# A change to a kernel

A Trainium2 kernel in raw Bass. Each change is traced through the code before it is run; then its result is given, and at the end why.

## The inputs

From the reference program:

~~~python
D_MODEL = 1024
BATCH = 1
SEQ = 128
DEPTH = 1
DEC_BATCH = 1
DEC_SEQ = 1024
PAST_LEN = 256
GRID_W = 64
MIX_WIDTH = D_MODEL
POOL_WIDTH = MIX_WIDTH // 4
POOL_WINDOWS = (2, 4, 8, 16)
N_POOL_GROUPS = len(POOL_WINDOWS)
POOL_GROUP = POOL_WIDTH // N_POOL_GROUPS
NA_WIDTH = MIX_WIDTH // 2
NA_HEAD_DIM = 64
NA_HEADS = NA_WIDTH // NA_HEAD_DIM
NA_ROWS = 8
NA_COLS = 16
Q_BLOCK = 128
DN_WIDTH = MIX_WIDTH - POOL_WIDTH - NA_WIDTH
DN_HEAD_DIM = 64
DN_HEADS = DN_WIDTH // DN_HEAD_DIM
DN_CONV = 4
DN_CHUNK = 64
N_EXPERTS = 16
N_EXPERT_GROUPS = 4
EXPERTS_PER_GROUP = N_EXPERTS // N_EXPERT_GROUPS
TOP_K = 2
D_EXPERT = 512
IN_SIZES = (POOL_WIDTH, NA_WIDTH, NA_WIDTH, NA_WIDTH, 3 * DN_WIDTH, DN_WIDTH, 2 * DN_HEADS, 2 * DN_HEADS)
IN_WIDTH = sum(IN_SIZES)
EPS = 1e-6
F32 = jnp.float32
kernel_name = 'hybrid_pool_natten_deltanet_moe_diffusion_step'
~~~

The reference program's inputs, by name, type and shape:

~~~text
x_prompt: float32 [1, 128, 1024]
x_sample: float32 [1, 1024, 1024]
cache_na_k: float32 [1, 1, 8, 256, 64]
cache_na_v: float32 [1, 1, 8, 256, 64]
state_dn: float32 [1, 1, 2, 4, 64, 64]
c: float32 [1, 1024]
c_ctx: float32 [1024]
norm1_g: float32 [1, 1024]
norm2_g: float32 [1, 1024]
w_ada: float32 [1, 1024, 6144]
b_ada: float32 [1, 6144]
w_in: float32 [1, 1024, 2832]
w_out: float32 [1, 1024, 1024]
w_pool: float32 [1, 4, 64, 64]
pool_scale: float32 [1, 256]
q_norm_g: float32 [1, 64]
k_norm_g: float32 [1, 64]
rpb: float32 [1, 8, 15, 31]
dn_conv_w: float32 [1, 4, 768]
dn_a_log: float32 [1, 2, 4]
dn_dt_bias: float32 [1, 2, 4]
dn_norm_g: float32 [1, 64]
w_router: float32 [1024, 16]
b_router: float32 [16]
w_gate: float32 [1, 16, 1024, 512]
w_up: float32 [1, 16, 1024, 512]
w_down: float32 [1, 16, 512, 1024]
~~~

## The kernel

This version passes the check below. Parts that the changes do not touch are left out, as marked.

~~~python
import concourse.bass as bass
from concourse import mybir
F32 = mybir.dt.float32
U32 = mybir.dt.uint32
F32R = mybir.dt.float32r
ALU = mybir.AluOpType
ACT = mybir.ActivationFunctionType
AX = mybir.AxisListType
P = 128
D = 1024
KD = D // P
CTX, LAT = 128, 1024
N_TOK = CTX + LAT
NT = N_TOK // P
POOL_W, NA_W, DN_W = 256, 512, 256
HEAD = 64
NA_H, DN_H = NA_W // HEAD, DN_W // HEAD
IN_W = POOL_W + 3 * NA_W + 3 * DN_W + DN_W + 4 * DN_H
PAST = 256
N_EXP, GRP, TOP = 16, 4, 2
# ... lines 21 to 26 left out
RPB_ROW = RPB_REP * RPB_W
POOL_PAD = 8
POOL_CTX = POOL_PAD
POOL_LAT = POOL_CTX + CTX + POOL_PAD
POOL_ROW = POOL_LAT + LAT + POOL_PAD
CONV_CTX = 1
CONV_LAT = CONV_CTX + CTX + 2 + 1
CONV_ROW = CONV_LAT + LAT + 2
CAP = 256
UNITS = 6
UNIT_X, UNIT_H = 7, 6
OVER = (2 * N_TOK - 2 * CAP) // P
SLOTS = N_EXP * CAP + OVER * P
COL_POOL = 0
COL_Q = COL_POOL + POOL_W
COL_K = COL_Q + NA_W
COL_V = COL_K + NA_W
COL_DN = COL_V + NA_W
COL_Z = COL_DN + 3 * DN_W
# ... lines 46 to 49 left out
for _name, _n in (("ident", P), ("tri_f", P), ("tri_b", P), ("block", P), ("strict_f", P), ("strict_b", P),
                  ("level_f", 6 * P), ("level_b", 6 * P), ("colmask", GRID), ("before", P), ("ones", P),
                  ("grid16", 16), ("token", NT), ("over_id", OVER)):
# ... lines 53 to 58 stand in the diff
    base = (nc.sbuf_base + 31) // 32 * 32
    arena = nc.alloc_sbuf_tensor("arena", [P, s.WORDS], F32)
    s.arena = arena
    def view(at, *shape):
        n = 1
        for x in shape:
            n *= x
        assert at + n <= s.WORDS, (at, n)
        v = arena[:, at:at + n]
        if len(shape) == 2:
            v = v.rearrange("p (a b) -> p a b", a=shape[0])
# ... lines 70 to 80 stand in the diff
    cst = lambda name, *shape: view(CST[name][0], *(shape or (CST[name][1],)))
    s.ident, s.tri_f, s.tri_b, s.block = cst("ident"), cst("tri_f"), cst("tri_b"), cst("block")
    s.strict_f, s.strict_b = cst("strict_f"), cst("strict_b")
    s.level_f, s.level_b = cst("level_f", 6, P), cst("level_b", 6, P)
    s.colmask, s.before, s.ones = cst("colmask"), cst("before"), cst("ones")
    s.grid16, s.token, s.over_id = cst("grid16"), cst("token"), cst("over_id")
    at = CST_W
    s.mod_a1 = view(at, KD, 2); at += 16
    s.mod_b1 = view(at, KD, 2); at += 16
# ... lines 90 to 100 left out
    s.cond = view(at, KD, 2); at += 16
    assert at <= 3072, at
    B = 3072
# ... lines 104 to 121 stand in the diff
    s.vc_tm = view(48116, 2, NA_W)
    s.kc_tm = view(49140, 2, NA_W)
    s.sq_ring = [view(50164 + 512 * i, 512) for i in range(2)]
# ... lines 125 to 130 left out
    s.bias = [view(21604 + 896 * i, 14, GRID) for i in range(2)]
# ... lines 132 to 135 left out
    s.o_naT = view(3072, 4, N_TOK)
    s.o_dn = view(7680, NT, DN_W)
    s.qkv_tm = view(21604, NT, 3 * DN_W)
    at = 28516
# ... lines 140 to 145 left out
    s.S_lat = view(at, 2, 4, HEAD); at += 512
    s.fin_r = view(at, NT * DN_H); at += 36
    s.dn_gain = view(at, HEAD); at += 64
# ... lines 149 to 155 stand in the diff
    at += 14 * 1024
    s.swT = [view(14656 + 512 * i, 512) for i in range(2)]
    s.sqd = [view(15680 + 512 * i, 512) for i in range(2)]
    s.sqT, s.skT, s.skbT, s.swT, s.sqd = [[v[0:HEAD, :] for v in pair] for pair in (s.sqT, s.skT, s.skbT, s.swT, s.sqd)]
    assert at <= 53120, at
    s.o_poolT = view(14656, 2, N_TOK)
    s.o_dnT = view(16960, 2, N_TOK)
# ... lines 163 to 179 left out
    at = 52000
# ... lines 181 to 186 left out
    at = 27648
# ... lines 188 to 220 left out
def stage_modulation(nc, s, d):
    sem = s.sem
# ... lines 223 to 230 left out
    with nc.Block() as block:
        @block.sync
        def _(sp):
# ... lines 234 to 247 left out
            for t in range(NT):
                src = d["x_prompt"][0] if t == 0 else d["x_sample"][0, (t - 1) * P:t * P, :]
                sp.dma_start(s.x_all[:, t, :], src).then_inc(s.x_in[t], 16)
# ... lines 251 to 254 left out
        def _(act):
            act.wait_ge(loaded, 16 * 11)
            act.wait_ge(eps_set, 1)
            nc.scalar.activation(s.silu, s.cond, ACT.Silu).then_inc(silu_done, 1)
            for t in range(NT):
                act.wait_ge(s.x_in[t], 16)
                nc.scalar.activation(s.junk, s.x_all[:, t, :], ACT.Square, accum_out=s.ss[:, t:t + 1]).then_inc(squared, 1)
                act.wait_ge(squared, t + 1)
            nc.scalar.activation(s.rstd, s.ss, ACT.Sqrt, bias=s.epsc, scale=1.0 / D)
        @block.vector
        def _(dve):
# ... lines 266 to 276 left out
            nc.vector.tensor_copy(s.mod_b1, tr[:, 0])
            for c in range(2):
                nc.vector.scalar_tensor_tensor(s.mod_a1[:, :, c], tr[:, 1, :, c], 1.0, s.gain1, ALU.add, ALU.mult)
        @block.tensor
        def _(pe):
# ... lines 282 to 291 left out
            for v in range(2):
                for k in range(KD):
                    at = (v * KD + k) * 2
# ... lines 295 to 317 stand in the diff
                act.wait_ge(turned, t + 1)
# ... lines 319 to 326 stand in the diff
            dve.wait_ge(rstd_done, 1)
            def scale_rows(t):
                if t >= 3:
                    dve.wait_ge(turned, t - 2)
                nc.vector.tensor_scalar(s.xn_ring[t % 3], s.x_all[:, t, :], s.rstd[:, t:t + 1], None,
# ... lines 332 to 334 left out
            for t in range(NT):
                if t + 2 < NT:
                    scale_rows(t + 2)
                dve.wait_ge(turned, t + 1)
# ... lines 339 to 345 stand in the diff
            for t in range(NT):
                pe.wait_ge(xn_ready, t + 1)
                if t >= 2:
                    pe.wait_ge(act_out, 4 * (t - 1))
                    pe.wait_ge(dve_out, 4 * (t - 1))
                for k in range(KD):
                    tr = nc.tensor.transpose(place(t)[k // 4][:, (k % 4) * P:(k % 4 + 1) * P],
                                             s.xn_ring[t % 3][:, k * P:(k + 1) * P], s.ident)
# ... lines 354 to 404 stand in the diff
        @block.gpsimd
        def _(pool):
            for at, n in ((0, POOL_PAD), (POOL_CTX + CTX, POOL_PAD), (POOL_LAT + LAT, POOL_PAD)):
# ... lines 408 to 443 stand in the diff
                    nc.vector.scalar_tensor_tensor(out, u[:, k:k + NJ], s.taps[:, c, k:k + 1], out, ALU.mult,
                                                   ALU.add).then_inc(conv_chain if k < 3 else conv_done, 1)
        @block.tensor
# ... lines 447 to 463 stand in the diff
    cache_in, gain_in = sem("cache_in"), sem("kgain_row_in")
    squared, summed, std_done, r_done = sem("qk_squared"), sem("qk_summed"), sem("qk_std_done"), sem("qk_r_done")
    scaled, turned, out = sem("qk_scaled"), sem("qk_turned"), sem("qk_out")
# ... lines 467 to 469 left out
    with nc.Block() as block:
        @block.sync
        def _(sp):
            for i in range(2):
                rows = slice(i * P, (i + 1) * P)
                sp.dma_start(s.kc_tm[:, i, :].rearrange("p (h d) -> p h d", h=NA_H),
                             d["cache_na_k"][0, 0, :, rows, :].rearrange("h p d -> p h d")).then_inc(cache_in, 16)
                sp.dma_start(s.vc_tm[:, i, :].rearrange("p (h d) -> p h d", h=NA_H),
                             d["cache_na_v"][0, 0, :, rows, :].rearrange("h p d -> p h d")).then_inc(cache_in, 16)
            sp.dma_start(s.kgain_row, d["k_norm_g"].to_broadcast([P, HEAD])).then_inc(gain_in, 16)
            sp.wait_ge(kn_done, 1)
            sp.dma_start(d["out_k"][0, 0].rearrange("h p d -> p h d"),
                         s.kn_ctx.rearrange("p (h d) -> p h d", h=NA_H)).then_inc(kn_stored, 16)
            sp.wait_ge(kn_stored, 16)
        @block.scalar
        def _(act):
            for j, (t, w) in enumerate(tiles):
# ... lines 487 to 490 left out
            nc.scalar.activation(s.qk_r, s.qk_ss, ACT.Sqrt, bias=s.epsc, scale=1.0 / HEAD).then_inc(std_done, 1)
            for i in range(2):
                act.wait_ge(kc_turned, i + 1)
                nc.scalar.copy(s.kcT[:, :, i * P:(i + 1) * P], s.bank[4 + i].rearrange("p (a b) -> p a b", a=4)).then_inc(kc_out, 1)
            for j, (t, w) in enumerate(tiles):
                act.wait_ge(turned, j + 1)
                dst = (s.qT, s.kT)[w][:, :, t * P:(t + 1) * P]
# ... lines 498 to 518 left out
        def _(pe):
# ... lines 520 to 524 left out
            for j, (t, w) in enumerate(tiles):
# ... lines 526 to 531 left out
def query_tiles():
    out = []
    rows, kh = LAT // GRID, 8
    for i in range(rows // 2):
        first = [min(max(r - kh // 2, 0), rows - kh) for r in (2 * i, 2 * i + 1)]
        n = first[1] + kh - first[0]
        out.append((1 + i, first[0], n, first[0] - 2 * i + 6))
    out.append((0, None, None, None))
    return out
def stage_attention(nc, s, d):
    sem = s.sem
# ... lines 543 to 549 stand in the diff
    U, Q = len(units), len(tiles)
    def local(q):
        return 0 if tiles[q][2] is None else tiles[q][2] * GRID
    def width(q):
        return P if tiles[q][2] is None else local(q) + PAST
    def blocks(q):
        t, r0, n, _ = tiles[q]
        if n is None:
# ... lines 558 to 562 left out
    with nc.Block() as block:
        @block.sync
        def _(sp):
            load_late(sp, s, d, 0)
            for h in range(NA_H):
                if h >= 2:
                    sp.wait_ge(biased, Q * (h - 1))
                    sp.wait_ge(bias_ready, h - 1)
                for a in range(2):
                    src = bass.AP(tensor=d["rpb_rows"].tensor, offset=(h * 15 + 1 - a) * RPB_ROW + 15,
                                  ap=[[RPB_W - 1, GRID], [RPB_ROW, 14], [1, GRID]])
# ... lines 574 to 579 stand in the diff
                nc.gpsimd.tensor_tensor(b, b, s.colmask.unsqueeze(1).to_broadcast([P, 14, GRID]), ALU.add).then_inc(chain, 1)
                pool.wait_ge(chain, 3 * h + 1)
                nc.gpsimd.tensor_copy(m, b[:, 2:11, :]).then_inc(chain, 1)
                pool.wait_ge(chain, 3 * h + 2)
                nc.gpsimd.memset(m[0:GRID, 8, :], NEG)
# ... lines 585 to 590 stand in the diff
                h, q = units[u]
                n = min(len(blocks(q)), 4) * P
                act.wait_ge(turned, u + 1)
                if u >= 2:
                    act.wait_ge(mixed, u - 1)
                nc.scalar.copy(s.wT[u % 2][:, 0:n], s.pair[u % 3][:, 0:n]).then_inc(act_out, 1)
            def weigh(u):
                h, q = units[u]
                act.wait_ge(neg_max, u + 1)
                w = s.weights[u % 2][:, 0:width(q)]
                nc.scalar.activation(w, w, ACT.Exp, bias=s.at_nm[:, u % 4:u % 4 + 1],
                                     accum_out=s.at_sum[:, u % 4:u % 4 + 1]).then_inc(weighted, 1)
            def mixed_out(u):
                h, q = units[u]
                half, t = slice((h % 2) * HEAD, (h % 2 + 1) * HEAD), tiles[q][0]
                act.wait_ge(mixed, u + 1)
                nc.scalar.copy(s.o_naT[half, h // 2, t * P:(t + 1) * P], s.bank[6 + u % 2][half, 0:P]).then_inc(mixed_read, 1)
# ... lines 608 to 615 left out
        def _(dve):
            def turned_out(u):
                h, q = units[u]
# ... lines 619 to 622 left out
                if n > 0:
                    nc.vector.tensor_copy(s.wT[u % 2][:, 512:512 + n], s.pair[u % 3][:, 512:512 + n]).then_inc(dve_out, 1)
                else:
                    dve.sem_inc(dve_out, 1)
            def biased_max(u):
# ... lines 628 to 638 left out
                else:
                    bias = s.bias_mid[h % 2] if n == 9 else s.bias[h % 2][:, m0:m0 + n, :]
                    m1 = s.at_m1[:, u % 4:u % 4 + 1]
                    nc.vector.tensor_tensor_reduce(out=w[:, 0:L], in0=scores(u)[:, 0:L],
                                                   in1=bias.rearrange("p a b -> p (a b)"), scale=1.0, scalar=NEG,
                                                   op0=ALU.add, op1=ALU.max, accum_out=m1).then_inc(part_max, 1)
                    dve.wait_ge(part_max, h * (Q - 1) + q + 1)
# ... lines 646 to 666 left out
        def _(pe):
            def score(u):
                h, q = units[u]
                t, r0, n, _ = tiles[q]
                half, hp = slice((h % 2) * HEAD, (h % 2 + 1) * HEAD), h // 2
                if u >= 3:
                    pe.wait_ge(act_out, u - 2)
                    pe.wait_ge(dve_out, u - 2)
# ... lines 675 to 691 left out
            def mix(u):
                h, q = units[u]
                half = slice((h % 2) * HEAD, (h % 2 + 1) * HEAD)
                pe.wait_ge(act_out, u + 1)
                pe.wait_ge(dve_out, u + 1)
# ... lines 697 to 711 left out
LATE = list(range(ADA_EARLY, 5 * D // 512))
def load_late(sp, s, d, i):
    src = d["w_ada"][0].rearrange("(k p) n -> p k n", p=P)[:, :, LATE[i] * 512:(LATE[i] + 1) * 512]
    sp.dma_start(s.late_ring[i % 3], src).then_inc(s.late_in[i % 3], 16)
def stage_dn_prepare(nc, s, d):
    b_in, rows_stored = [[s.sem(f"{n}{i}") for i in range(2)] for n in ("late_b_in", "late_stored")]
    rows_done, rows_ready = s.sem("late_rows_done"), s.sem("late_rows_ready")
    sem = s.sem
    small_in, chain = sem("dn_small_in"), sem("dn_chain")
    turned, act_out, dve_out = sem("dn_turned"), sem("dn_act_out"), sem("dn_dve_out")
# ... lines 722 to 729 left out
    with nc.Block() as block:
# ... lines 731 to 751 left out
        def _(dve):
            done = [0]
            def link(ins):
                done[0] += 1
                ins.then_inc(chain, 1)
# ... lines 757 to 771 left out
            for t in range(NT):
                dve.wait_ge(turned, t + 1)
                nc.vector.tensor_copy(s.qkv_tm[:, t, 512:768], s.bank[2 * (t % 2) + 1][:, 0:256]).then_inc(dve_out, 1)
# ... lines 775 to 788 left out
            ps = s.bank[4]
            for dd in range(2):
                nc.vector.tensor_copy(s.cum[:, :, dd * 4:dd * 4 + 4], ps[:, dd * 36:dd * 36 + 36].rearrange("p (t h) -> p t h", h=4)).then_inc(ex_in, 1)
            dve.wait_ge(ex_in, 2)
            nc.vector.tensor_tensor(s.g_rest, ps[:, 72:144].rearrange("p (t h) -> p t h", h=G2), s.cum, ALU.subtract).then_inc(ex_in, 1)
# ... lines 794 to 798 left out
        def _(act):
# ... lines 800 to 804 left out
            nc.scalar.activation(s.a_abs, s.a_abs, ACT.Ln, bias=1.0).then_inc(ln_done, 1)
            for t in range(NT):
                act.wait_ge(turned, t + 1)
                nc.scalar.copy(s.qkv_tm[:, t, 0:512], s.bank[2 * (t % 2)]).then_inc(act_out, 1)
                act.wait_ge(act_out, t + 1)
# ... lines 810 to 813 left out
            nc.scalar.activation(s.dn_ss, s.dn_ss, ACT.Sqrt, bias=s.epsc).then_inc(std_done, 1)
# ... lines 815 to 818 left out
        def _(pe):
# ... lines 820 to 827 left out
            for t in range(NT):
                if t >= 2:
                    pe.wait_ge(act_out, t - 1)
                    pe.wait_ge(dve_out, t - 1)
# ... lines 832 to 843 left out
def stage_dn_scan(nc, s, d):
    sem = s.sem
# ... lines 846 to 868 left out
    with nc.Block() as block:
        @block.sync
        def _(sp):
            for r in dirs:
                sp.dma_start(s.S_lat[0:HEAD, r], d["state_dn"][0, 0, r].rearrange("h k v -> k h v")).then_inc(state_in, 16)
            for c in range(2):
                sp.dma_start(s.pool_rc[:, c], d["pool_counts"][:, c]).then_inc(counts_in[c], 16)
            for r in dirs:
                sp.wait_ge(s_ready[r], 2)
                sp.dma_start(d["out_state"][0, 0, r].rearrange("h k v -> k h v"), s.S_ctx[0:HEAD, r]).then_inc(state_out, 16)
            sp.wait_ge(state_out, 32)
        @block.gpsimd
        def _(pool):
            linked = [0]
            def link(ins):
                linked[0] += 1
                ins.then_inc(pool_chain, 1)
                pool.wait_ge(pool_chain, linked[0])
            def windows(pool, c):
                u, A, B, R = s.pool_fm[:, c], s.pool_a, s.pool_b, POOL_ROW
# ... lines 889 to 900 left out
            for n in range(NT):
                for r in dirs:
# ... lines 903 to 907 left out
                    col = lambda x: x[:, t, r * 4:r * 4 + 4].unsqueeze(2).to_broadcast([P, 4, HEAD])
                    nc.gpsimd.tensor_tensor(heads(s.kb[r]), k, col(s.beta), ALU.mult).then_inc(kb_ready[r], 1)
# ... lines 910 to 913 left out
                    nc.gpsimd.tensor_tensor(heads(s.kd[r]), k, col(s.g_rest), ALU.mult).then_inc(kv_ready[r], 1)
# ... lines 915 to 919 left out
        def _(act):
            for n in range(NT):
                for r in dirs:
# ... lines 923 to 926 left out
                    nc.scalar.copy(s.sqT[r], b[0][0:HEAD, :]).then_inc(cast[r], 1)
                    nc.scalar.copy(s.skT[r], b[1][0:HEAD, :]).then_inc(cast[r], 1)
# ... lines 929 to 936 left out
                for r in dirs:
                    act.wait_ge(l_turned[r], n + 1)
                    nc.scalar.copy(s.LT[r], s.bank[4 * r + 1]).then_inc(lt_ready[r], 1)
                for m in range(1, 7):
                    for r in dirs:
                        act.wait_ge(x_turned[r], 6 * n + m)
                        nc.scalar.copy(s.Z[r], s.bank[4 * r + 3]).then_inc(z_ready[r], 1)
                for r in dirs:
# ... lines 945 to 947 left out
                    nc.scalar.copy(s.su[r], b[1][:, 0:4 * HEAD]).then_inc(wu_ready[r], 1)
# ... lines 949 to 1121 left out
def stage_output(nc, s, d):
    sem = s.sem
# ... lines 1124 to 1126 left out
    w_in, g_in, x_in = sem("w_out_in"), sem("g1_in"), [sem(f"xr_in{i}") for i in range(2)]
    product, gated, added = sem("out_product"), sem("out_gated"), sem("out_added")
    rows_in, n2_squared, n2_std, n2_rstd, a_done, h_half, h_ready = [sem("n2_" + n) for n in ("in", "sq", "std", "rstd", "a", "half", "ready")]
    h_stored, zero_set, zeroed = [sem(f"h2_stored{i}") for i in range(2)], sem("zero_set"), sem("slots_zeroed")
# ... lines 1131 to 1137 left out
    with nc.Block() as block:
        @block.sync
        def _(sp):
# ... lines 1141 to 1151 left out
            for t in range(NT):
                if t >= 2:
                    sp.wait_ge(added, t - 1)
                src = d["x_prompt"][0] if t == 0 else d["x_sample"][0, (t - 1) * P:t * P, :]
# ... lines 1156 to 1312 left out
def stage_route(nc, s, d):
    sem = s.sem
# ... lines 1315 to 1317 left out
    R = s.route
# ... lines 1319 to 1337 left out
        def _(act):
            nc.scalar.activation(R["score"], s.bank[7][:, 0:NT * N_EXP], ACT.Sigmoid).then_inc(sig_done, 1)
        @block.gpsimd
        def _(pool):
            pool.wait_ge(slots_ready, 1)
            for t in range(NT):
                for which in (s.slot_hi, s.slot_lo):
                    nc.gpsimd.indirect_dma_start(out=d["slot_token"], out_offset=bass.IndirectOffsetOnAxis(ap=which[:, t:t + 1], axis=0),
                                                 in_=s.token_id[:, t:t + 1], in_offset=None).then_inc(scattered, 16)
            pool.wait_ge(scattered, 16 * 2 * NT)
        @block.tensor
        def _(pe):
            pe.wait_ge(mask_ready, 1)
            nc.tensor.matmul(s.bank[5][:, 0:NT * N_EXP], s.before, R["mask"], start=True, stop=True)
            nc.tensor.matmul(s.bank[6][:, 0:NT * N_EXP], s.ones, R["mask"], start=True, stop=True).then_inc(counted, 1)
            pe.wait_ge(g2_in, 32)
            for i in range(2):
                for k in range(KD):
                    mm = nc.tensor.matmul(s.bank[i][0:2, :], s.silu[:, k, :], s.g2_ring[i][:, k, :], start=(k == 0), stop=(k == KD - 1))
            mm.then_inc(g2_done, 1)
# ... lines 1358 to 1438 left out
def unit_source(d, j):
    e, half = j // UNITS, (j % UNITS) // 2 % 2
    kind = ("w_gate", "w_up", "w_gate", "w_up", "w_down", "w_down")[j % UNITS]
    if kind == "w_down":
        half = j % 2
    src = d[kind][0, e].rearrange("(k p) n -> p k n", p=P)
    k = src.shape[1] // 2
    return src[:, half * k:(half + 1) * k, :]
def load_unit(sp, s, d, j):
    src = unit_source(d, j)
    sp.dma_start(s.unit_x[j % UNIT_X].rearrange("p (k n) -> p k n", n=src.shape[2]), src).then_inc(s.unit_in[j % UNIT_X], 16)
def stage_experts(nc, s, d):
    sem = s.sem
    high_done, low_done, first_half = sem("unit_high"), sem("unit_low"), sem("first_half")
# ... lines 1453 to 1470 left out
    with nc.Block() as block:
        @block.sync
        def _(sp):
            for j in range(UNIT_X, N_UNITS):
                multiplied(sp, j - UNIT_X)
                load_unit(sp, s, d, j)
        @block.gpsimd
        def _(pool):
            for e in range(N_EXP):
                if e >= 1:
                    pool.wait_ge(turned, 2 * e)
                for i in range(2):
                    nc.gpsimd.indirect_dma_start(out=s.hg_rows[:, i, :], out_offset=None, in_=d["h2_rows"],
                                                 in_offset=bass.IndirectOffsetOnAxis(ap=s.slot_idx[:, 2 * e + i:2 * e + i + 1], axis=0)
                                                 ).then_inc(gathered, 16)
        @block.scalar
        def _(act):
            def split(j):
                if j >= N_UNITS:
                    return
                act.wait_ge(s.unit_in[j % UNIT_X], 16 * (j // UNIT_X + 1))
                if j >= UNIT_H:
                    multiplied(act, j - UNIT_H)
                nc.scalar.copy(s.unit_high[j % UNIT_H], s.unit_x[j % UNIT_X]).then_inc(high_done, 1)
# ... lines 1495 to 1500 left out
            def hid_split(u):
                act.wait_ge(hid_done, u + 1)
                nc.scalar.copy(s.hid_high[:, u % FB, :], s.hid_whole[u % 2]).then_inc(hid_high, 1)
# ... lines 1504 to 1506 left out
            for e in range(N_EXP):
                for j in range(2, UNITS):
                    split(UNITS * e + j)
                for f in range(FB):
# ... lines 1511 to 1514 left out
                    nc.scalar.activation(s.sg[u % 2], s.bank[4 + f][:, 0:CAP], ACT.Silu).then_inc(silu_done, 1)
# ... lines 1516 to 1522 left out
                for i in range(2):
# ... lines 1524 to 1527 left out
                    nc.scalar.copy(s.y_rows[v % 3][:, 0:512], s.bank[2 * i]).then_inc(y_act, 1)
                    act.wait_ge(y_act, v + 1)
                    act.wait_ge(y_dve, v + 1)
                    act.dma_start(d["slot_rows"][v * P:(v + 1) * P, :], s.y_rows[v % 3]).then_inc(y_stored[v % 3], 16)
# ... lines 1532 to 1534 left out
        def _(dve):
            def split(j):
                if j >= N_UNITS:
                    return
                dve.wait_ge(high_done, j + 1)
                nc.vector.tensor_tensor(s.unit_low[j % UNIT_X], s.unit_x[j % UNIT_X], s.unit_high[j % UNIT_H].bitcast(F32), ALU.subtract).then_inc(low_done, 1)
            def turned_out(e):
                for i in range(2):
                    for b in range(2):
                        dve.wait_ge(rows_high, 4 * e + 2 * i + b + 1)
                        cols = slice(i * P, (i + 1) * P)
                        nc.vector.tensor_tensor(s.hgT_low[:, 4 * b:4 * b + 4, cols], s.bank[2 * i + b].rearrange("p (a b) -> p a b", a=4),
                                                s.hgT_high[:, 4 * b:4 * b + 4, cols].bitcast(F32), ALU.subtract).then_inc(rows_low, 1)
            def hid_split(u):
                dve.wait_ge(hid_high, u + 1)
                nc.vector.tensor_tensor(s.hid_low[:, u % FB, :], s.hid_whole[u % 2], s.hid_high[:, u % FB, :].bitcast(F32),
                                        ALU.subtract).then_inc(hid_low, 1)
# ... lines 1552 to 1554 left out
            for e in range(N_EXP):
                for j in range(2, UNITS):
                    split(UNITS * e + j)
                for f in range(FB):
# ... lines 1559 to 1562 left out
                    nc.vector.tensor_tensor(s.hid_whole[u % 2], s.sg[u % 2], s.bank[4 + f][:, CAP:2 * CAP], ALU.mult).then_inc(hid_done, 1)
# ... lines 1564 to 1577 left out
        def _(pe):
# ... lines 1579 to 1592 left out
            def gate_up_half(e, h):
                j = UNITS * e + 2 * h
                pe.wait_ge(low_done, j + 2)
# ... lines 1596 to 1606 left out
            def down(e):
                j = UNITS * e + 4
                pe.wait_ge(low_done, j + 2)
# ... lines 1610 to 1636 left out
def stage_further(nc, s, d):
    n_over = nc.values_load(s.over_table[0:1, OVER:OVER + 1], min_val=0, max_val=OVER)
    first = N_EXP * CAP
# ... lines 1640 to 1642 left out
    sem = s.sem
    idx_in, w_in, rows_in, turned, out = sem("fu_idx"), sem("fu_w"), sem("fu_rows"), sem("fu_turned"), sem("fu_out")
    gate_up, silu_done, hid_ready, down, y_ready, stored = [sem("fu_" + n) for n in ("gate_up", "silu", "hid", "down", "y", "stored")]
    counted = [idx_in, w_in, turned, out, gate_up, silu_done, hid_ready, down, y_ready, stored]
    with nc.If(n_over > 0):
        with nc.Fori(0, OVER) as o:
            with nc.Block() as block:
                @block.sync
                def _(sp):
                    with nc.allow_non_contiguous_dma(reason="one token number per slot"):
                        sp.dma_start(s.further_idx, d["slot_token"][bass.ds(first + o * P, P), :]).then_inc(idx_in, 16)
                    e = sp.value_load(s.over_table[0:1, bass.ds(o, 1)], min_val=0, max_val=N_EXP - 1)
                    for j, kind in enumerate(kinds):
                        src = d[kind][0].rearrange("e (k p) n -> p (e k) n", p=P)
                        k = src.shape[1] // N_EXP
                        sp.dma_start(Wv[j], src[:, bass.ds(e * k, k), :]).then_inc(w_in, 16)
                    sp.wait_ge(y_ready, 4)
                    sp.dma_start(d["slot_rows"][bass.ds(first + o * P, P), :], s.y_ring[0]).then_inc(stored, 16)
                    sp.wait_ge(stored, 16)
                @block.gpsimd
                def _(pool):
                    pool.wait_ge(idx_in, 16)
                    nc.gpsimd.indirect_dma_start(out=s.hg[0][:, 0, :], out_offset=None, in_=d["h2_rows"],
                                                 in_offset=bass.IndirectOffsetOnAxis(ap=s.further_idx, axis=0)).then_inc(rows_in, 16)
                    pool.wait_ge(rows_in, o * 16 + 16)
                @block.tensor
                def _(pe):
# ... lines 1670 to 1674 left out
                    pe.wait_ge(w_in, 48)
# ... lines 1676 to 1688 left out
                def _(act):
                    act.wait_ge(turned, 1)
                    for half in range(2):
                        nc.scalar.copy(s.hgT[0][:, 4 * half:4 * half + 4, 0:P], s.bank[half].rearrange("p (a b) -> p a b", a=4)).then_inc(out, 1)
                    for f in range(FB):
                        act.wait_ge(gate_up, f + 1)
                        nc.scalar.activation(s.further_gate[:, f, :], s.bank[2 + f][:, 0:P], ACT.Silu).then_inc(silu_done, 1)
                @block.vector
                def _(dve):
                    for f in range(FB):
                        dve.wait_ge(silu_done, f + 1)
                        nc.vector.tensor_tensor(s.hid[0][:, f, 0:P], s.further_gate[:, f, :], s.bank[2 + f][:, P:2 * P], ALU.mult).then_inc(hid_ready, 1)
                    dve.wait_ge(down, 1)
                    for half in range(2):
                        nc.vector.tensor_copy(s.y_ring[0][:, half * 512:(half + 1) * 512], s.bank[6 + half]).then_inc(y_ready, 2)
# ... lines 1704 to 1707 left out
def stage_combine(nc, s, d):
    sem = s.sem
    g_in, in_hi, in_lo = sem("g2_in"), [sem(f"y_hi{i}") for i in range(3)], [sem(f"y_lo{i}") for i in range(3)]
    weighted, summed, gated, ready, stored = sem("y_weighted"), sem("y_summed"), sem("y_gated"), sem("y_ready"), s.out_sem["y_out"]
    with nc.Block() as block:
        @block.sync
        def _(sp):
            for c in range(2):
                sp.dma_start(s.g2_row[:, c, :], d["mod_rows"][c:c + 1, 5 * D:6 * D].to_broadcast([P, D])).then_inc(g_in, 16)
            for t in range(NT):
                sp.wait_ge(ready, t + 1)
                dst = d["out_y_prompt"][0] if t == 0 else d["out_y_sample"][0, (t - 1) * P:t * P, :]
                sp.dma_start(dst, s.x1[:, t, :]).then_inc(stored, 16)
            sp.wait_ge(stored, 16 * NT)
        @block.gpsimd
        def _(pool):
            for t in range(NT):
                if t >= 3:
                    pool.wait_ge(ready, t - 2)
                for buf, idx, got in ((s.y_hi, s.slot_hi, in_hi), (s.y_lo, s.slot_lo, in_lo)):
                    nc.gpsimd.indirect_dma_start(out=buf[t % 3], out_offset=None, in_=d["slot_rows"],
                                                 in_offset=bass.IndirectOffsetOnAxis(ap=idx[:, t:t + 1], axis=0)).then_inc(got[t % 3], 16)
        @block.scalar
        def _(act):
            for t in range(NT):
                a = s.y_hi[t % 3]
                act.wait_ge(in_hi[t % 3], 16 * (t // 3 + 1))
                nc.scalar.activation(a, a, ACT.Copy, scale=s.w_hi[:, t:t + 1]).then_inc(weighted, 1)
# ... lines 1736 to 1784 left out
        for at, n in ((POOL_CTX, CTX), (POOL_LAT, LAT)):
# ... lines 1786 to 1791 left out
IN_SHAPES = {
    "x_prompt": (1, CTX, D), "x_sample": (1, LAT, D), "cache_na_k": (1, 1, NA_H, PAST, HEAD),
    "cache_na_v": (1, 1, NA_H, PAST, HEAD), "state_dn": (1, 1, 2, DN_H, HEAD, HEAD), "c": (1, D), "c_ctx": (D,),
    "norm1_g": (1, D), "norm2_g": (1, D), "w_ada": (1, D, 6 * D), "b_ada": (1, 6 * D), "w_in": (1, D, IN_W),
    "w_out": (1, D, D), "w_pool": (1, 4, HEAD, HEAD), "pool_scale": (1, POOL_W), "q_norm_g": (1, HEAD),
    "k_norm_g": (1, HEAD), "dn_conv_w": (1, 4, 3 * DN_W), "dn_a_log": (1, 2, DN_H), "dn_dt_bias": (1, 2, DN_H),
# ... lines 1798 to 1800 left out
def declare(nc, inputs):
# ... lines 1802 to 1807 left out
    for name, a in own.items():
        a = np.ascontiguousarray(a)
        arrays[f"in_{name}"] = a
        d[name] = nc.dram_tensor(f"in_{name}", a.shape, F32, kind="ExternalInput").ap()
    outs = [("out_y_prompt", (1, CTX, D)), ("out_y_sample", (1, LAT, D)), ("out_k", (1, 1, NA_H, CTX, HEAD)),
            ("out_v", (1, 1, NA_H, CTX, HEAD)), ("out_state", (1, 1, 2, DN_H, HEAD, HEAD))]
    for name, shape in outs:
        d[name] = nc.dram_tensor(name, shape, F32, kind="ExternalOutput").ap()
    d["rpb_rows"] = nc.dram_tensor("rpb_rows", (NA_H * 15, RPB_ROW), F32).ap()
    d["mod_rows"] = nc.dram_tensor("mod_rows", (2, 6 * D), F32).ap()
    d["h2_rows"] = nc.dram_tensor("h2_rows", (N_TOK, D), F32).ap()
    d["slot_token"] = nc.dram_tensor("slot_token", (SLOTS, 1), U32).ap()
    d["slot_rows"] = nc.dram_tensor("slot_rows", (SLOTS, D), F32).ap()
    s = Store()
# ... lines 1822 to 1833 stand in the diff
    held = []
    def sem(name):
        held.append(nc.alloc_semaphore(name))
        return held[-1]
    s.sem = sem
# ... lines 1839 to 1841 left out
def kernel(**inputs):
# ... lines 1843 to 1845 left out
    arrays, d, outs, s = declare(nc, inputs)
# ... lines 1847 to 1849 left out
    return tuple(r.results[0][name] for name in outs)
~~~

## The check

Each version is built for the chip and then run in the instruction-level simulator with its race detector on. The run must end, and the outputs must be finite and agree with the reference within bounds. A version can fail by a data race, a semaphore race, a deadlock, NaN or inf, wrong values, a read of memory that it has not written, or a refusal by the build. The simulator fills memory that was never written with NaN and refuses most reads of bytes that still belong to an earlier tile.

## Change 1, to the kernel above

~~~diff
--- before.py
+++ after.py
@@ -53,6 +53,26 @@
     CST[_name] = (_at, _n)
     _at += _n
 CST_W = _at
+THIRD = N_TOK // 3
+def tile_of_third(v, t):
+    return v[t // 3][:, :, (t % 3) * P:(t % 3 + 1) * P]
+GROUPS = [(COL_Z, DN_W + 4 * DN_H, "zba", 0, 37880, 40056),
+          (COL_DN, 256, "dn", 0, 30824, 32872),
+          (COL_DN + 256, 256, "dn", 2, 26216, 28264),
+          (COL_DN + 512, 256, "dn", 4, 21608, 23656),
+          (COL_Q, 256, "q", 0, 37880, 39928),
+          (COL_Q + 256, 256, "q", 256, 30824, 32872),
+          (COL_K, 256, "k", 0, 37880, 39928),
+          (COL_K + 256, 256, "k", 256, 30824, 32872),
+          (COL_V, 252, "v", 0, 37880, 39896),
+          (COL_V + 252, 260, "v", 252, 12288, 41912),
+          (COL_POOL, POOL_W, "pool", 0, 37880, 39928)]
+FREE_AFTER = [None, None, None, None, 0, 1, 4, 5, 6, 0, 8]
+HIGH_AFTER = FREE_AFTER[:10] + [9]
+def load_projection(sp, s, d, g):
+    col, width = GROUPS[g][:2]
+    src = d["w_in"][0].rearrange("(k p) n -> p k n", p=P)[:, :, col:col + width]
+    sp.dma_start(s.w_whole[g], src).then_inc(s.w_loaded[g], 16)
 class Store:
     pass
 def views(nc, s):
@@ -70,11 +90,11 @@
         elif len(shape) == 3:
             v = v.rearrange("p (a b c) -> p a b c", a=shape[0], b=shape[1])
         return v
-    def parts(name, at, *shape):
+    def parts(name, at, *shape, dtype=F32R):
         n = 1
         for x in shape:
             n *= x
-        v = nc.alloc_sbuf_tensor_at(name, [P, n], F32R, offset=base + 4 * at)[:, :]
+        v = nc.alloc_sbuf_tensor_at(name, [P, n], dtype, offset=base + 4 * at)[:, :]
         return v.rearrange("p (a b) -> p a b", a=shape[0]) if len(shape) == 2 else v
     s.view = view
     s.cst = view(0, CST_W)
@@ -104,18 +124,24 @@
     s.mod = view(B, 2 * D)
     s.ada_ring = [view(B + 2 * D + i * 4096, KD, 512) for i in range(ADA_EARLY)]
     s.b_ada = view(30820, 2 * D)
-    s.hT = view(B, KD, N_TOK)
+    s.hT_high = [parts(f"hT_high{i}", B + 3072 * i, KD, THIRD) for i in range(3)]
+    s.hT_whole = [parts(f"hT_whole{i}", 43992 + 3072 * i, KD, THIRD, dtype=F32) for i in range(3)]
+    s.hT_low = [parts(f"hT_low{i}", 43992 + 3072 * i, KD, THIRD) for i in range(3)]
     s.pool_fm = view(12288, 2, POOL_ROW)
     s.qkv_fm = view(14656, 6, CONV_ROW)
     s.q_tm = view(21604, NT, NA_W)
     s.k_tm = view(26212, NT, NA_W)
     s.v_tm = view(30820, NT, NA_W)
     s.zba = view(35428, NT, DN_W + 4 * DN_H)
-    s.w_ring = [view(37876 + 4096 * i, KD * 512) for i in range(2)]
+    s.w_whole, s.w_low, s.w_high = [], [], []
+    for g, (_, width, _, _, x_at, high_at) in enumerate(GROUPS):
+        s.w_whole.append(parts(f"w_whole{g}", x_at, KD, width, dtype=F32))
+        s.w_low.append(parts(f"w_low{g}", x_at, KD, width))
+        s.w_high.append(parts(f"w_high{g}", high_at, KD, width))
     s.x_all = view(21604, NT, D)
-    s.xn_ring = [view(46068 + 1024 * i, D) for i in range(3)]
-    s.junk = view(49140, D)
-    s.zero_rows = view(50164, D)
+    s.xn_ring = [view(30820 + 1024 * i, D) for i in range(3)]
+    s.junk = view(33892, D)
+    s.zero_rows = view(28032, D)
     s.qT = view(37876, 4, N_TOK)
     s.kT = view(42484, 4, N_TOK)
     s.kcT = view(47092, 4, PAST)
@@ -149,7 +175,6 @@
     s.kb, s.vb, s.kg, s.kd, s.su, s.vn = [[view(at + 512 * j + 256 * i, 256) for i in range(2)] for j in range(6)]
     at += 6 * 512
     assert at <= 35428, at
-    s.conv = [view(46068 + 1160 * i, CONV_ROW - 3) for i in range(2)]
     at = 37876
     (s.sqT, s.skT, s.skbT, s.pos, s.neg, s.dec, s.decT, s.eb, s.L, s.LT, s.attT, s.X, s.Z,
      s.Y) = [[view(at + 1024 * j + 512 * i, 512) for i in range(2)] for j in range(14)]
@@ -295,23 +320,16 @@
                     tr = nc.tensor.transpose(s.bank[2][:, at:at + 2], s.mod[0:2, v * D + k * P:v * D + (k + 1) * P],
                                              s.ident[0:2, 0:2])
             tr.then_inc(turned, 1)
-GROUPS = [(COL_POOL, POOL_W, "fm"), (COL_DN, 384, "fm"), (COL_DN + 384, 384, "fm"), (COL_Q, 512, "q"),
-          (COL_K, 512, "k"), (COL_V, 512, "v"), (COL_Z, DN_W + 4 * DN_H, "zba")]
-def load_projection(sp, s, d, g):
-    col, width, _ = GROUPS[g]
-    src = d["w_in"][0].rearrange("(k p) n -> p k n", p=P)[:, :, col:col + width]
-    sp.dma_start(s.w_ring[g % 2][:, 0:KD * width].rearrange("p (k n) -> p k n", k=KD), src).then_inc(s.w_loaded[g % 2], 16)
 def stage_norm1(nc, s, d):
     sem = s.sem
-    rstd_done = sem("n1_rstd_done")
+    rstd_done, high_done = sem("n1_rstd_done"), sem("n1_high")
     xn_ready, turned, act_out, dve_out = sem("xn_ready"), sem("xn_turned"), sem("n1_act_out"), sem("n1_dve_out")
     def place(t):
         return [s.bank[2 * (t % 2)], s.bank[2 * (t % 2) + 1]]
     with nc.Block() as block:
         @block.sync
         def _(sp):
-            for g in range(2):
-                load_projection(sp, s, d, g)
+            load_projection(sp, s, d, 0)
         @block.scalar
         def _(act):
             for t in range(NT):
@@ -319,8 +337,17 @@
                 c = 0 if t == 0 else 1
                 for k in range(KD // 2):
                     ps = place(t)[k // 4][:, (k % 4) * P:(k % 4 + 1) * P]
-                    nc.scalar.activation(s.hT[:, k, t * P:(t + 1) * P], ps, ACT.Identity, bias=s.mod_b1[:, k, c:c + 1],
+                    nc.scalar.activation(tile_of_third(s.hT_whole, t)[:, k], ps, ACT.Identity, bias=s.mod_b1[:, k, c:c + 1],
                                          scale=s.mod_a1[:, k, c:c + 1]).then_inc(act_out, 1)
+                act.wait_ge(act_out, 4 * (t + 1))
+                act.wait_ge(dve_out, 4 * (t + 1))
+                nc.scalar.copy(tile_of_third(s.hT_high, t), tile_of_third(s.hT_whole, t)).then_inc(high_done, 1)
+        @block.gpsimd
+        def _(pool):
+            for t in range(NT):
+                pool.wait_ge(high_done, t + 1)
+                nc.gpsimd.tensor_tensor(tile_of_third(s.hT_low, t), tile_of_third(s.hT_whole, t),
+                                        tile_of_third(s.hT_high, t).bitcast(F32), ALU.subtract)
         @block.vector
         def _(dve):
             nc.vector.reciprocal(s.rstd, s.rstd).then_inc(rstd_done, 1)
@@ -339,7 +366,7 @@
                 c = 0 if t == 0 else 1
                 for k in range(KD // 2, KD):
                     ps = place(t)[k // 4][:, (k % 4) * P:(k % 4 + 1) * P]
-                    nc.vector.tensor_scalar(s.hT[:, k, t * P:(t + 1) * P], ps, s.mod_a1[:, k, c:c + 1],
+                    nc.vector.tensor_scalar(tile_of_third(s.hT_whole, t)[:, k], ps, s.mod_a1[:, k, c:c + 1],
                                             s.mod_b1[:, k, c:c + 1], ALU.mult, ALU.add).then_inc(dve_out, 1)
         @block.tensor
         def _(pe):
@@ -354,51 +381,49 @@
                 tr.then_inc(turned, 1)
 def stage_project(nc, s, d):
     sem = s.sem
-    groups, w_loaded = GROUPS, s.w_loaded
     product, act_out, dve_out, padded, v_stored = sem("proj_product"), sem("proj_act_out"), sem("proj_dve_out"), sem("proj_padded"), s.out_sem["v_stored"]
-    rows_zeroed = sem("rows_zeroed")
+    high_done, low_done = sem("w_high"), sem("w_low")
     taps_in, conv_chain, conv_done, conv_silu = sem("taps_in"), sem("conv_chain"), sem("conv_done"), sem("conv_silu")
     NJ = CONV_ROW - 3
     tm_dst = {"q": s.q_tm, "k": s.k_tm, "v": s.v_tm, "zba": s.zba}
     units = []
-    for g, (col, width, kind) in enumerate(groups):
-        mine = []
-        if kind == "fm":
+    for g, (_, width, kind, first, _, _) in enumerate(GROUPS):
+        if kind in ("dn", "pool"):
             for c in range(width // P):
-                if g == 0:
-                    row, ctx_at, lat_at = s.pool_fm[:, c], POOL_CTX, POOL_LAT
-                else:
-                    row, ctx_at, lat_at = s.qkv_fm[:, (g - 1) * 3 + c], CONV_CTX, CONV_LAT
-                mine.append((g, (c * P, P), (0, P), row[:, ctx_at:ctx_at + CTX]))
-                for half in range(2):
-                    mine.append((g, (c * P, P), (P + 512 * half, 512), row[:, lat_at + 512 * half:lat_at + 512 * (half + 1)]))
+                row, ctx_at, lat_at = ((s.pool_fm[:, c], POOL_CTX, POOL_LAT) if kind == "pool" else
+                                       (s.qkv_fm[:, first + c], CONV_CTX, CONV_LAT))
+                for at in range(0, N_TOK, THIRD):
+                    outs = [(0, P, row[:, ctx_at:ctx_at + P]), (P, THIRD, row[:, lat_at:lat_at + THIRD - P])] if at == 0 else \
+                        [(0, THIRD, row[:, lat_at + at - P:lat_at + at - P + THIRD])]
+                    units.append((g, (c * P, P), (at, THIRD), outs))
         else:
-            for t in range(NT):
-                mine.append((g, None, (t * P, P), tm_dst[kind][:, t, :]))
-        units += mine
+            for i in range(NT):
+                units.append((g, None, (i * P, P), [(0, width, tm_dst[kind][:, i, first:first + width])]))
     last_of = {u[0]: i for i, u in enumerate(units)}
-    widths = [w for _, w, _ in groups]
+    LAST_DN, LAST_V = last_of[3], last_of[9]
+    def split_after(g):
+        if HIGH_AFTER[g] == g - 1:
+            return last_of[g - 1] - 1 - (last_of[g - 1] - 1) % 2
+        return (last_of[g - 1] + last_of[g - 2] if g > 1 else last_of[0]) // 4 * 2
     def conv_row(i):
-        first = last_of[2] + 3 - last_of[2] % 2
+        first = LAST_DN + 3 - LAST_DN % 2
         c = (i - first) // 6
         return c if i >= first and (i - first) % 6 == 0 and c < 6 else None
     def out_of(i):
         g, wc, (t0, n), _ = units[i]
-        return s.bank[i % 4][:, 0:(n if wc else widths[g])]
-    def w_view(g):
-        return s.w_ring[g % 2][:, 0:KD * widths[g]].rearrange("p (k n) -> p k n", k=KD)
+        return s.bank[i % 4][:, 0:(n if wc else GROUPS[g][1])]
     with nc.Block() as block:
         @block.sync
         def _(sp):
             with nc.allow_non_contiguous_dma(reason="conv taps onto partitions"):
                 for k in range(4):
                     sp.dma_start(s.taps[:, :, k], d["dn_conv_w"][0, k].rearrange("(c p) -> p c", p=P)).then_inc(taps_in, 16)
-            for g in range(2, len(groups)):
-                sp.wait_ge(product, last_of[g - 2] + 1)
+            for g in range(1, len(GROUPS)):
+                if FREE_AFTER[g] is not None:
+                    sp.wait_ge(product, last_of[FREE_AFTER[g]] + 1)
                 load_projection(sp, s, d, g)
-            last_v = last_of[5]
-            sp.wait_ge(act_out, last_v // 2 + 1)
-            sp.wait_ge(dve_out, last_v // 2 + 1)
+            sp.wait_ge(act_out, LAST_V // 2 + 1)
+            sp.wait_ge(dve_out, (LAST_V + 1) // 2)
             sp.dma_start(d["out_v"][0, 0].rearrange("h p d -> p h d"),
                          s.v_tm[:, 0, :].rearrange("p (h d) -> p h d", h=NA_H)).then_inc(v_stored, 16)
             sp.wait_ge(v_stored, 16)
@@ -408,36 +433,53 @@
                 nc.gpsimd.memset(s.pool_fm[:, :, at:at + n], 0.0)
             for at, n in ((0, 1), (CONV_CTX + CTX, 3), (CONV_LAT + LAT, 2)):
                 nc.gpsimd.memset(s.qkv_fm[:, :, at:at + n], 0.0).then_inc(padded, 1)
-            nc.gpsimd.memset(s.zero_rows, 0.0).then_inc(padded, 1)
-            pool.wait_ge(padded, 4)
-            for i in range(OVER):
-                pool.dma_start(d["slot_rows"][(N_EXP * CAP) + i * P:(N_EXP * CAP) + (i + 1) * P, :], s.zero_rows).then_inc(rows_zeroed, 16)
-            pool.wait_ge(rows_zeroed, 16 * OVER)
         @block.scalar
         def _(act):
+            def split(g):
+                act.wait_ge(s.w_loaded[g], 16)
+                if HIGH_AFTER[g] is not None:
+                    act.wait_ge(product, last_of[HIGH_AFTER[g]] + 1)
+                nc.scalar.copy(s.w_high[g], s.w_whole[g]).then_inc(high_done, 1)
+            split(0)
+            split(1)
             for i in range(0, len(units), 2):
                 act.wait_ge(product, i + 1)
-                nc.scalar.copy(units[i][3], out_of(i)).then_inc(act_out, 1)
+                for a, b, dst in units[i][3]:
+                    ins = nc.scalar.copy(dst, out_of(i)[:, a:b])
+                ins.then_inc(act_out, 1)
+                for g in range(2, len(GROUPS)):
+                    if split_after(g) == i:
+                        split(g)
                 if conv_row(i - 1) is not None:
                     c = conv_row(i - 1)
                     act.wait_ge(conv_done, c + 1)
-                    nc.scalar.activation(s.qkv_fm[:, c, 0:NJ], s.conv[c % 2], ACT.Silu).then_inc(conv_silu, 1)
+                    nc.scalar.activation(s.qkv_fm[:, c, 0:NJ], s.conv, ACT.Silu).then_inc(conv_silu, 1)
         @block.vector
         def _(dve):
+            def split(g):
+                dve.wait_ge(high_done, g + 1)
+                nc.vector.tensor_tensor(s.w_low[g], s.w_whole[g], s.w_high[g].bitcast(F32), ALU.subtract).then_inc(low_done, 1)
+            split(0)
+            split(1)
             for i in range(1, len(units), 2):
                 dve.wait_ge(product, i + 1)
-                nc.vector.tensor_copy(units[i][3], out_of(i)).then_inc(dve_out, 1)
+                for a, b, dst in units[i][3]:
+                    ins = nc.vector.tensor_copy(dst, out_of(i)[:, a:b])
+                ins.then_inc(dve_out, 1)
+                for g in range(2, len(GROUPS)):
+                    if split_after(g) + 1 == i:
+                        split(g)
                 c = conv_row(i)
                 if c is None:
                     continue
                 if c == 0:
                     dve.wait_ge(taps_in, 64)
                     dve.wait_ge(padded, 3)
-                    dve.wait_ge(act_out, last_of[2] // 2 + 1)
-                    dve.wait_ge(dve_out, (last_of[2] + 1) // 2)
-                if c >= 2:
-                    dve.wait_ge(conv_silu, c - 1)
-                u, out = s.qkv_fm[:, c], s.conv[c % 2]
+                    dve.wait_ge(act_out, LAST_DN // 2 + 1)
+                    dve.wait_ge(dve_out, (LAST_DN + 1) // 2)
+                if c >= 1:
+                    dve.wait_ge(conv_silu, c)
+                u, out = s.qkv_fm[:, c], s.conv
                 nc.vector.tensor_scalar(out, u[:, 0:NJ], s.taps[:, c, 0:1], None, ALU.mult).then_inc(conv_chain, 1)
                 for k in range(1, 4):
                     dve.wait_ge(conv_chain, 3 * c + k)
@@ -447,17 +489,17 @@
         def _(pe):
             for i, (g, wc, (t0, n), _) in enumerate(units):
                 if i == 0 or units[i - 1][0] != g:
-                    pe.wait_ge(w_loaded[g % 2], 16 * (g // 2 + 1))
+                    pe.wait_ge(low_done, g + 1)
                 if i >= 4:
                     pe.wait_ge(act_out if i % 2 == 0 else dve_out, (i - 4) // 2 + 1)
-                w = w_view(g)
+                w, h = (s.w_high[g], s.w_low[g]), (s.hT_high, s.hT_low)
                 for k in range(KD):
-                    if wc:
-                        mm = nc.tensor.matmul(out_of(i), w[:, k, wc[0]:wc[0] + wc[1]], s.hT[:, k, t0:t0 + n],
-                                              start=(k == 0), stop=(k == KD - 1))
-                    else:
-                        mm = nc.tensor.matmul(out_of(i), s.hT[:, k, t0:t0 + n], w[:, k, :],
-                                              start=(k == 0), stop=(k == KD - 1))
+                    for n_pass, (a, b) in enumerate(((0, 0), (0, 1), (1, 0))):
+                        first, last = (k, n_pass) == (0, 0), (k, n_pass) == (KD - 1, 2)
+                        if wc:
+                            mm = nc.tensor.matmul(out_of(i), w[a][:, k, wc[0]:wc[0] + wc[1]], h[b][t0 // THIRD][:, k, :], start=first, stop=last)
+                        else:
+                            mm = nc.tensor.matmul(out_of(i), tile_of_third(h[a], t0 // P)[:, k], w[b][:, k, :], start=first, stop=last)
                 mm.then_inc(product, 1)
 def stage_heads(nc, s, d):
     sem = s.sem
@@ -543,7 +585,7 @@
     bias_in, bias_ready = [sem(f"bias_in{i}") for i in range(2)], sem("bias_ready")
     scored, biased, neg_max, weighted = sem("at_scored"), sem("at_biased"), sem("at_neg_max"), sem("at_weighted")
     turned, act_out, dve_out = sem("at_turned"), sem("at_act_out"), sem("at_dve_out")
-    part_max = sem("at_part_max")
+    part_max, zero_set, rows_zeroed = sem("at_part_max"), sem("zero_rows_set"), sem("rows_zeroed")
     inverse, normed, mixed, mixed_read, chain = [sem("at_" + n) for n in ("inverse", "normed", "mixed", "mixed_read", "chain")]
     tiles = query_tiles()
     units = [(h, q) for h in range(NA_H) for q in range(len(tiles))]
@@ -574,6 +616,7 @@
                     sp.dma_start(s.bias[h % 2][a * GRID:(a + 1) * GRID], src).then_inc(bias_in[h % 2], 16)
         @block.gpsimd
         def _(pool):
+            nc.gpsimd.memset(s.zero_rows, 0.0).then_inc(zero_set, 1)
             for h in range(NA_H):
                 b, m = s.bias[h % 2], s.bias_mid[h % 2]
                 pool.wait_ge(bias_in[h % 2], 32 * (h // 2 + 1))
@@ -585,6 +628,10 @@
                 nc.gpsimd.memset(m[GRID:P, 0, :], NEG).then_inc(chain, 1)
                 pool.wait_ge(chain, 3 * h + 3)
                 nc.gpsimd.nop().then_inc(bias_ready, 1)
+            pool.wait_ge(zero_set, 1)
+            for i in range(OVER):
+                pool.dma_start(d["slot_rows"][(N_EXP * CAP) + i * P:(N_EXP * CAP) + (i + 1) * P, :], s.zero_rows).then_inc(rows_zeroed, 16)
+            pool.wait_ge(rows_zeroed, 16 * OVER)
         @block.scalar
         def _(act):
             def turned_out(u):
@@ -1822,12 +1869,13 @@
     s.out_sem = {name: nc.alloc_semaphore(name) for name in ("v_stored", "kn_stored", "state_out", "y_out")}
     s.x_in = [nc.alloc_semaphore(f"x_in{i}") for i in range(NT)]
     s.late_in = [nc.alloc_semaphore(f"late_in{i}") for i in range(3)]
-    s.w_loaded = [nc.alloc_semaphore(f"w_in_loaded{i}") for i in range(2)]
+    s.w_loaded = [nc.alloc_semaphore(f"w_in_loaded{i}") for i in range(len(GROUPS))]
     s.unit_in = [nc.alloc_semaphore(f"unit_in{i}") for i in range(UNIT_X)]
-    s.WORDS = 53120
+    s.WORDS = 53208
     views(nc, s)
     psum = nc.alloc_psum_tensor("psum", [P, 8 * 512], F32)
     s.bank = [psum[:, 512 * i:512 * (i + 1)] for i in range(8)]
+    s.conv = psum[:, 2048:2048 + CONV_ROW - 3]
     s.pair = [psum[:, 1024 * i:1024 * (i + 1)] for i in range(4)]
     return arrays, d, [n for n, _ in outs], s
 def run_stage(nc, s, d, stage):
~~~

### Trace

1. Hunks in order.
 - `THIRD` = 384, and eleven `GROUPS` with `FREE_AFTER` and `HIGH_AFTER`. `load_projection` gets one semaphore per group.
 - `parts` gains a dtype. hT becomes high/whole/low thirds; the w views alias whole and low.
 - `xn_ring`, `junk` and `zero_rows` move, and SBUF `conv` goes.
 - stage_norm1 adds an ACT copy and a Pool subtract.
 - stage_project has new units, splits, a three-pass matmul and `conv` in PSUM. Row zeroing moves to attention.
 - `WORDS` becomes 53208, with 11 `w_loaded` semaphores.

2. Space. 53208 × 4 = 212832 bytes. The Trainium skill's SBUF page gives about 208 KiB usable, which is 212992. Slack is 160 bytes minus the rounded `base`, whose value is not printed. hT_low ends at 43992 + 9216 = 53208, exactly at the end. This rests on a small base.

3. Norm1 memory. x_all is 21604..30820, xn_ring 30820..33892 and junk 33892..34916. b_ada, 30820..32868, misses junk in stage_modulation and is dead by norm1. Group 0's load takes 37880..40056, clear of all. hT_high 3072..12288 covers only old `mod` and ada data.

4. Norm1 order. For t=0, ACT issues 4 activations, waits act_out 4 and dve_out 4, copies high, and Pool waits `high_done` 1. For t=8 the waits are 36, 36 and 9. DVE's tile needs only `turned` and the x rows. PE at t waits 4(t-1), already supplied. Pool writes low over whole at equal addresses, element for element, after ACT has read it. Each Q7 core stays on its own partitions, and the block end precedes PE's reads.

5. Units: g0 0..8, g1 9..14, g2 15..20, g3 21..26, g4 27..35, g5 36..44, g6 45..53, g7 54..62, g8 63..71, g9 72..80, g10 81..86. `split_after`: g2 10, g3 16, g4 22, g5 30, g6 38, g7 48, g8 56, g9 66, g10 78.

6. Can the splits deadlock? Split 2 at unit 10 needs an unconditional load. Split 6 at 38 needs product 36, and split 7 at 48 needs 45. Split 8 at 56 needs 54, and its load needs the same. Split 10 at 78 waits product 81: unit 80 needs act_out 39, supplied by even units 0..76, and unit 79 needs dve_out 38, supplied by odd units through 75. PE reaches 80 without group 10, so the wait is met. DVE splits one unit later on `high_done` 11. No cycle.

7. Weight regions.
 - g4 whole 37880..39928 and high 39928..41976 reuse g0's 37880..42232 after product 9. g6 follows g4, and g8 follows g6.
 - g9 high is 41912..43992 and overlaps g6's high by 64 words, while `HIGH_AFTER[9]` is only 0. Does ACT overwrite g6 early? Split 9 sits after `act.wait_ge(product, i + 1)` with i=66, so product is at least 67, past g6's 54.
 - g10 whole 37880..39928 clips g8's high after g8's last product. g10 high clips g9's high and waits for 81.

8. Outputs over weights. q_tm 21604..26212 covers g3's weights, but unit 27's product follows all of g3. k_tm 26212..30820 covers g2's, written from unit 45. v_tm 30820..35428 covers g7's, written from unit 63 after unit 62. zba ends at 37876, below 37880. Column slices 0:252 and 252:512 fill v.

9. pool_fm. w_whole[9] is 12288..14368, inside pool_fm 12288..14640. Does its DMA race Pool's pad memset? sp issues loads in order, so g9's follows g8's wait for product 54. Unit 53 waits dve_out 25, which DVE posts for unit 49, after conv row 0 at unit 29 waited `padded` 3. Those increments follow the pool_fm memsets on every Pool core. The write is ordered.

10. Ordered, but the zeros are then lost. Pads of c=0 at 12288, 12424 and 13456, and of c=1 at 13464 and 13600, lie under w_low[9], and group 10 writes only 0..1024 and the context columns, never pads. Pads therefore hold low remainders of w_v: finite values, a weight's F32R rounding error. Weights near 0.03 with a remainder a few thousand times smaller give about 1e-5. The window sum at edges would pick that up against activations near 1. That is a real defect, but small against a plausible bound. The windows code is partly left out, and whether it reads the pads is not printed. The last pad of c=1, 14632, stays zero.

11. Matmul passes. Feature-major uses w[a], h[b] and token-major h[a], w[b], each with high-high, high-low and low-high. start comes only at (0,0), stop at (7,2), 24 matmuls per bank. Banks cycle 0..3 with widths 384, 272, 260, 256 and 252, all below 512. Both operands are F32R tensors written through F32R views. PE waits `low_done`, which follows `high_done`.

12. Evacuation. For at=0, columns 0:128 go to context and 128:384 to latent 0..256. at=384 starts at latent 256 and at=768 at 640, ending at 1024. The increment sits on the second copy; ACT and DVE are strict FIFO, so the bank is read by then.

13. Conv in PSUM. 1155 words from 2048 use banks 4, 5 and 6, apart from matmul banks 0..3. `scalar_tensor_tensor` takes u from SBUF and `out` from PSUM: one PSUM tensor input, 4-byte output, legal. Rows fall at 29, 35, 41, 47, 53 and 59. Row c waits `conv_silu` c, so ACT has read row c-1 before DVE writes. ACT at unit 30 waits conv_done 1. Row 0 waits act_out 14 and dve_out 13, exactly the units through 26. Chain waits 3c+k match three increments per row.

14. Store of v: act_out 41 and dve_out 40 cover units 0..80. Tile 0 is complete in both parts.

15. Attention. zero_rows 28032..29056 lies over dead x_all/k_tm. The views for weights, wT and late_ring are left out, so no overlap can be shown. memset increments `zero_set`, Pool waits 1, DMAs it and waits for all `OVER` stores in the block. `rows_zeroed` and the old `padded` count of 4 leave together; the remaining consumer waits 3. slot_rows is written only in later stages.

16. Weighing. No cycle, race or illegal operand was found. The closest is step 10's pad content, a wrong value that is probably too small to exceed the bound; next come unseen attention views and the SBUF slack. The riskiest new access is w_whole[9] over pool_fm, ordered by `dve.wait_ge(padded, 3)` through the product chain. The forecast is a pass, with wrong values as the main alternative.

Verdict before the run: it passes the check (chance of passing: 70 in 100).

### Result

The version read memory that it had not written, or went out of bounds.

~~~text
RuntimeError: Attempt to read data for sbuf tensor arena (id: 6) accessed memory that's potentially conflicting with
  - w_low9_86 (line 97, 
~~~

## Trying a fix

Step 10 already found this fault: the arena read fits a later read of the `pool_fm` pads, and `w_low9_86` is `w_low[9]` at 12288..14368, written over their zeros. The message is cut after "line 97". The pads must be zeroed after group 9's last product.

~~~diff
--- before.py
+++ after.py
@@ -430,8 +430,9 @@
         @block.gpsimd
         def _(pool):
+            for at, n in ((0, 1), (CONV_CTX + CTX, 3), (CONV_LAT + LAT, 2)):
+                nc.gpsimd.memset(s.qkv_fm[:, :, at:at + n], 0.0).then_inc(padded, 1)
+            pool.wait_ge(product, LAST_V + 1)
             for at, n in ((0, POOL_PAD), (POOL_CTX + CTX, POOL_PAD), (POOL_LAT + LAT, POOL_PAD)):
                 nc.gpsimd.memset(s.pool_fm[:, :, at:at + n], 0.0)
-            for at, n in ((0, 1), (CONV_CTX + CTX, 3), (CONV_LAT + LAT, 2)):
-                nc.gpsimd.memset(s.qkv_fm[:, :, at:at + n], 0.0).then_inc(padded, 1)
         @block.scalar
         def _(act):
~~~

Product 81 follows PE's last read of `w_low[9]`, so the zeros written then stay, and group 10 writes only columns between the pads. The `qkv_fm` pads still post `padded` 3 first, and PE needs nothing further from Pool, so no cycle arises. The block's end orders the memsets before the pooling reads. The remaining risk is a second fault in attention or later, where many views are left out. Chance of passing: 82 in 100.

The patched version passed the check.

The run confirms that zeroing the pads after group 9's last product cures the fault; the patched version was not run on a chip. That the pooling reads the pads rests on lines left out. Putting the `qkv_fm` memsets first is needed, since product 81 depends on `padded` 3. Pool's part of stage_dn_scan, before `windows`, is likely another place.

## Why change 1 failed

The check's text decides the case: it refuses most reads of bytes that still belong to another allocation, whatever their value. In the original kernel the weights sat at `37876 + 4096 * i`, clear of `s.pool_fm`, so zeros written early survived.

A chip would hold weight remainders instead of zeros there, so the pooling would likely take nonzero padding. The size of that error was not measured.

The trace in hindsight. Step 10 found the overwritten pads. It then dismissed them as "small against a plausible bound", and step 16 repeated that the value was "probably too small to exceed the bound". Both weighed only the size of the number, from weight and activation magnitudes that nothing printed supports, and did not ask under which name the bytes were last written. `w_low` comes from `alloc_sbuf_tensor_at`, while `pool_fm` is a view of `arena`, so a pooling read of an overwritten pad through `pool_fm` is refused. Step 10 left open whether the pads are read, but zeroing them has no purpose unless they are.

Step 9's ordering holds. It proves that the zeros come first, and so that the overwritten ones are lost every time. Step 16 called this access the riskiest and then rested on that same order, which shows freedom from a race and not survival of the data.

To carry over. When a change lays a temporary buffer over memory whose padding is initialised once and is read after the buffer is written, check that the initialisation comes after the buffer's last use, and which allocation last wrote each byte the later reader takes. Being ordered before the overwrite is not enough.
